# Tail of the last FFN down projection: late weight splits into xh/xl, the final LayerNorm through PSUM, and a two-part variance for the last token tile

A Trainium2 kernel in raw Bass, reviewed for correctness before it was run.

## The reference

~~~python
import jax, jax.numpy as jnp
from jax import lax
import numpy as np
D_MODEL = 1024
BATCH = 1
SEQ = 512
DEPTH = 2
N_MIXERS = 2
CONV_CH = D_MODEL
CONV_KERNEL = 31
GMLP_CHUNK = 128
GMLP_GROUPS = 8
GMLP_DFF = 2 * D_MODEL
GMLP_HALF = GMLP_DFF // 2
GMLP_GROUP_CH = GMLP_HALF // GMLP_GROUPS
FFN_HIDDEN = 2816
FFN_CONV = 3
DEEPNORM_ALPHA = (2.0 * DEPTH) ** 0.25
DEEPNORM_BETA = (8.0 * DEPTH) ** -0.25
LN_EPS = 1e-5
N_CONV_LAYERS = (DEPTH + 1) // 2
N_GMLP_LAYERS = DEPTH // 2
kernel_name = "hybrid_conformer_gmlp_deepnorm"
def layer_norm(x, g, b):
    xf = x.astype(jnp.float32)
    mu = jnp.mean(xf, axis=-1, keepdims=True)
    xc = xf - mu
    var = jnp.mean(xc * xc, axis=-1, keepdims=True)
    y = xc * lax.rsqrt(var + LN_EPS)
    return (y * g.astype(jnp.float32) + b.astype(jnp.float32)).astype(x.dtype)
def causal_depthwise_conv(x, w, b):
    k, c = w.shape
    y = lax.conv_general_dilated(
        x, w[:, None, :].astype(x.dtype), window_strides=(1,), padding=[(k - 1, 0)],
        dimension_numbers=("NWC", "WIO", "NWC"), feature_group_count=c)
    return y + b
def conformer_conv_module(x, w_in, b_in, w_dw, b_dw, ln_g, ln_b, w_out, b_out):
    h = x @ w_in + b_in
    a, gate = jnp.split(h, 2, axis=-1)
    h = a * jax.nn.sigmoid(gate)
    h = causal_depthwise_conv(h, w_dw, b_dw)
    h = jax.nn.silu(layer_norm(h, ln_g, ln_b))
    return h @ w_out + b_out
def chunked_spatial_gating(x, w_in, b_in, ln_g, ln_b, w_s, b_s, w_out, b_out):
    bsz, t, _ = x.shape
    z = jax.nn.gelu(x @ w_in + b_in, approximate=False)
    u, v = jnp.split(z, 2, axis=-1)
    v = layer_norm(v, ln_g, ln_b)
    n_chunks = t // GMLP_CHUNK
    v = v.reshape(bsz, n_chunks, GMLP_CHUNK, GMLP_GROUPS, GMLP_GROUP_CH)
    mask = jnp.tril(jnp.ones((GMLP_CHUNK, GMLP_CHUNK), dtype=bool))
    w_causal = jnp.where(mask[None], w_s, jnp.zeros((), w_s.dtype))
    s = jnp.einsum("gts,bnsgc->bntgc", w_causal, v) + b_s.T[:, :, None]
    s = s.reshape(bsz, t, GMLP_HALF)
    return (u * s) @ w_out + b_out
def conv_ffn(x, w_up, b_up, w_dw, b_dw, w_down, b_down):
    h = x @ w_up + b_up
    h = causal_depthwise_conv(h, w_dw, b_dw)
    g, val = jnp.split(h, 2, axis=-1)
    return (jax.nn.silu(g) * val) @ w_down + b_down
def setup_inputs(seed: int = 0) -> dict:
    key = jax.random.key(seed)
    ks = iter(jax.random.split(key, 32))
    def nrm(shape, std):
        return jax.random.normal(next(ks), shape, jnp.float32) * std
    def xavier_out(shape):
        fan_in, fan_out = shape[-2], shape[-1]
        return nrm(shape, DEEPNORM_BETA * (2.0 / (fan_in + fan_out)) ** 0.5)
    na, nb, d = N_CONV_LAYERS, N_GMLP_LAYERS, D_MODEL
    inp = {}
    inp["x"] = nrm((BATCH, SEQ, d), 1.0)
    inp["conv_w_in"] = nrm((na, d, 2 * CONV_CH), d ** -0.5)
    inp["conv_b_in"] = nrm((na, 2 * CONV_CH), 0.02)
    inp["conv_w_dw"] = nrm((na, CONV_KERNEL, CONV_CH), CONV_KERNEL ** -0.5)
    inp["conv_b_dw"] = nrm((na, CONV_CH), 0.02)
    inp["conv_ln_g"] = 1.0 + nrm((na, CONV_CH), 0.05)
    inp["conv_ln_b"] = nrm((na, CONV_CH), 0.02)
    inp["conv_w_out"] = xavier_out((na, CONV_CH, d))
    inp["conv_b_out"] = nrm((na, d), 0.02)
    inp["gmlp_w_in"] = nrm((nb, d, GMLP_DFF), d ** -0.5)
    inp["gmlp_b_in"] = nrm((nb, GMLP_DFF), 0.02)
    inp["gmlp_ln_g"] = 1.0 + nrm((nb, GMLP_HALF), 0.05)
    inp["gmlp_ln_b"] = nrm((nb, GMLP_HALF), 0.02)
    inp["gmlp_w_s"] = nrm((nb, GMLP_GROUPS, GMLP_CHUNK, GMLP_CHUNK), 0.5 * GMLP_CHUNK ** -0.5)
    inp["gmlp_b_s"] = 1.0 + nrm((nb, GMLP_GROUPS, GMLP_CHUNK), 0.1)
    inp["gmlp_w_out"] = xavier_out((nb, GMLP_HALF, d))
    inp["gmlp_b_out"] = nrm((nb, d), 0.02)
    inp["ffn_w_up"] = nrm((DEPTH, d, 2 * FFN_HIDDEN), d ** -0.5)
    inp["ffn_b_up"] = nrm((DEPTH, 2 * FFN_HIDDEN), 0.02)
    inp["ffn_w_dw"] = nrm((DEPTH, FFN_CONV, 2 * FFN_HIDDEN), FFN_CONV ** -0.5)
    inp["ffn_b_dw"] = nrm((DEPTH, 2 * FFN_HIDDEN), 0.02)
    inp["ffn_w_down"] = xavier_out((DEPTH, FFN_HIDDEN, d))
    inp["ffn_b_down"] = nrm((DEPTH, d), 0.02)
    inp["norm1_g"] = 1.0 + nrm((DEPTH, d), 0.05)
    inp["norm1_b"] = nrm((DEPTH, d), 0.02)
    inp["norm2_g"] = 1.0 + nrm((DEPTH, d), 0.05)
    inp["norm2_b"] = nrm((DEPTH, d), 0.02)
    return inp
def reference(x, conv_w_in, conv_b_in, conv_w_dw, conv_b_dw, conv_ln_g, conv_ln_b,
              conv_w_out, conv_b_out, gmlp_w_in, gmlp_b_in, gmlp_ln_g, gmlp_ln_b,
              gmlp_w_s, gmlp_b_s, gmlp_w_out, gmlp_b_out, ffn_w_up, ffn_b_up,
              ffn_w_dw, ffn_b_dw, ffn_w_down, ffn_b_down, norm1_g, norm1_b,
              norm2_g, norm2_b):
    for i in range(DEPTH):
        j = i // N_MIXERS
        if i % N_MIXERS == 0:
            y = conformer_conv_module(x, conv_w_in[j], conv_b_in[j], conv_w_dw[j], conv_b_dw[j],
                                      conv_ln_g[j], conv_ln_b[j], conv_w_out[j], conv_b_out[j])
        else:
            y = chunked_spatial_gating(x, gmlp_w_in[j], gmlp_b_in[j], gmlp_ln_g[j], gmlp_ln_b[j],
                                       gmlp_w_s[j], gmlp_b_s[j], gmlp_w_out[j], gmlp_b_out[j])
        x = layer_norm(DEEPNORM_ALPHA * x + y, norm1_g[i], norm1_b[i])
        y = conv_ffn(x, ffn_w_up[i], ffn_b_up[i], ffn_w_dw[i], ffn_b_dw[i],
                     ffn_w_down[i], ffn_b_down[i])
        x = layer_norm(DEEPNORM_ALPHA * x + y, norm2_g[i], norm2_b[i])
    return x
_drawn_inputs = setup_inputs
def setup_inputs(seed=0):
    import zlib
    import numpy as np
    out = dict(_drawn_inputs(seed))
    spreads = {}
    factors = {'conv_b_in': 8.0,
     'conv_b_dw': 6.127,
     'conv_ln_g': 4.127,
     'conv_ln_b': 8.0,
     'conv_b_out': 4.019,
     'gmlp_b_in': 8.0,
     'gmlp_ln_g': 8.0,
     'gmlp_ln_b': 42.643,
     'gmlp_b_out': 4.05,
     'ffn_b_up': 5.427,
     'ffn_b_dw': 5.555,
     'ffn_b_down': 2.798,
     'gmlp_b_s': 2.877}
    for name, (base, spread) in spreads.items():
        noise = np.random.default_rng([zlib.crc32(name.encode()), seed]).standard_normal(out[name].shape)
        drawn = base * np.exp(spread * noise) if base else spread * noise
        out[name] = __import__('jax').numpy.asarray(drawn.astype(out[name].dtype))
    for name, factor in factors.items():
        out[name] = (out[name] * factor).astype(out[name].dtype)
    return out
~~~

## The kernel before

This version passed the check below.

Parts that the change does not touch are left out, as marked.

~~~python
import concourse.bass as bass
from concourse import mybir
P = 128
D = 1024
SEQ = 512
DEPTH = 2
NT = SEQ // P
KD = D // P
HID = 2816
KH = HID // P
KQ = KH // 2
HALF = 512
TAPS = 31
PAD = TAPS - 1
FTAPS = 3
FPAD = FTAPS - 1
GROUPS = 8
ALPHA = (2.0 * DEPTH) ** 0.25
EPS = 1e-5
UNIT = 1024
LINE = 64
ROW = 2048
U_CONV_IN = 0
U_CONV_OUT = U_CONV_IN + 2 * KD
U_UP0 = U_CONV_OUT + KD
DOWN = 3 * KQ + (KQ + 1) // 2
U_DOWN0 = U_UP0 + 2 * KH
U_GV = U_DOWN0 + DOWN
U_GU = U_GV + KD
U_GOUT = U_GU + KD
U_UP1 = U_GOUT + KD
U_DOWN1 = U_UP1 + 2 * KH
UNITS = U_DOWN1 + DOWN
U_DOWN = (U_DOWN0, U_DOWN1)
U_UP = (U_UP0, U_UP1)
SUMMED = DOWN - KQ
RAW = 4
RING = 4
LEAD = 3
FIRST = 2
SLICE = 2
LAST = 4
FOURTH = DOWN - 3 * KQ
EARLY = (U_UP0, U_GV, U_UP1)
BEFORE_EARLY = (U_UP0 - 1, U_UP1 - 1)
IS_EARLY = [u in BEFORE_EARLY or any(e <= u < e + RING for e in EARLY) for u in range(UNITS)]
IN_RING = [u for u in range(UNITS) if not IS_EARLY[u]]
PE_TAPS = [5, 5, 5, 5, 5, 5, 8] + [20]
GP_TAPS = [9, 9, 9, 9, 9, 9, 6]
LAST_PE = [17, 20]
LAST_GP = [9, 11]
PE_FROM = [TAPS - n for n in PE_TAPS]
DV_TAPS = [TAPS - n - g for n, g in zip(PE_TAPS, GP_TAPS)]
LAST_DV = [TAPS - n - g for n, g in zip(LAST_PE, LAST_GP)]
UNIT_BANKS = 3
PRODS = 4
AT_ONCE = PRODS + 1
ZC_PARTS = [0, 1, 2, 4, 6, KD]
LAST_AT = 11
UNIT_4_AT = 10
POOL_TILES = 2
POOL_LAST = [4, 4, 4, 3]
BY_DMA = range(LEAD + 2, U_CONV_OUT + 2)
HCOLS = SEQ // 2
HALVES = [slice(0, HCOLS), slice(HCOLS, SEQ)]
HT = NT // 2
ROOT_AT = 6
HALF_AT = 2
HQ = SEQ // 2
AHEAD = 4
SUM_DMAS = [6 * len(range(j, KQ, AHEAD)) + (KQ % 2 if j == (KQ - 1) % AHEAD else 0) for j in range(AHEAD)]
GROUP = 2
ROWS_AT = 7
NG = (KQ + GROUP - 1) // GROUP
READS = 12
(R_P1, R_P2, R_P3, R_P7, R_P7L, R_P4) = range(0, READS, 2)
C_CIN_B = 0
C_CDW_W = C_CIN_B + 2 * KD
C_CDW_B = C_CDW_W + KD * TAPS
C_CLN_G = C_CDW_B + KD
C_CLN_B = C_CLN_G + KD
C_GU_B = C_CLN_B + KD
C_FUP_B = C_GU_B + KD
C_FDW_W = C_FUP_B + DEPTH * KH * 2
C_FDW_B = C_FDW_W + DEPTH * KH * 2 * FTAPS
NPAR = C_FDW_B + DEPTH * KH * 2
(R_N1G, R_N1B, R_N2G, R_N2B, R_N3G, R_N3B, R_N4G, R_N4B, R_BO1, R_BO2, R_BO3, R_BO4,
 R_GVB, R_GLG, R_GLB, R_GBS, NROW) = range(17)
def build_trunk(nc, x_tm_d, x_fm_d, weights_d, params_d, rows_d, spatial_d, out_d):
    f32 = mybir.dt.float32
    f32r = mybir.dt.float32r
    ALU = mybir.AluOpType
    ACT = mybir.ActivationFunctionType
    base = (nc.sbuf_base + 63) // 64 * 64
    at = [base]
    def place(name, shape, dt, offset=None):
        size = 4
        for n in shape[1:]:
            size *= n
        if offset is None:
            offset = at[0]
            at[0] += (size + LINE - 1) // LINE * LINE
        return nc.alloc_sbuf_tensor_at(name, shape, dt, offset=offset)
    ident = place("ident", [P, P], f32)
    half_m = place("half_m", [P, NT], f32)
    spare = place("spare", [P, NT], f32)
    stats = place("stats", [P, NT, 3, 6], f32)
    mv = place("mv", [P, NT, 2], f32)
    veps = place("veps", [P, NT], f32)
    rstd = place("rstd", [P, NT], f32)
    sums = place("sums", [P, NT, 2], f32)
    negm = place("negm", [P, NT], f32)
    sqs = place("sqs", [P, NT], f32)
    at[0] = (at[0] + ROW - 1) // ROW * ROW
    raw = place("raw", [P, RAW, UNIT], f32)
    wh = place("wh", [P, RING, UNIT], f32r)
    wl = place("wl", [P, RING, UNIT], f32r)
    xh = place("xh", [P, KD, SEQ], f32r)
    xl = place("xl", [P, KD, SEQ], f32r)
    res = place("res", [P, NT, D], f32)
    par = place("par", [P, NPAR], f32)
    brow = place("brow", [P, D], f32)
    s0 = at[0]
    at[0] += 2 * 2080 + 4 * 2048
    grow = place("grow", [P, D], f32, s0)
    brow_n = place("brow_n", [P, D], f32, s0 + 4096)
    bsrow = place("bsrow", [P, GROUPS, P], f32, s0 + 8192)
    gpad = place("gpad", [P, FPAD + SEQ], f32, s0)
    vpad = place("vpad", [P, FPAD + SEQ], f32, s0 + 2080)
# ... lines 130 to 152 left out
    CW = PAD + SEQ
# ... lines 154 to 186 left out
    summed_d = nc.dram_tensor("summed", (DEPTH, SUMMED, P, UNIT), f32, kind="Internal").ap()
    ps = nc.alloc_psum_tensor("ps", [P, 8, 512], f32)
# ... lines 189 to 244 left out
    PAD_TAPS = 2 * 2 * FTAPS
    gs = sem("gs")
    pr = sem("pr")
    h_hi = sem("h_hi")
    h_lo = sem("h_lo")
    w_copied = [sem(f"w_copied{i}") for i in range(KQ)]
    w_sum = [sem(f"w_sum{j}") for j in range(AHEAD)]
    a_sum = sem("a_sum")
    s4_sum = sem("s4_sum")
    v7_sum = sem("v7_sum")
    a_hi = sem("a_hi")
    a_lo = sem("a_lo")
    p3_end = sem("p3_end")
    u_ok = sem("u_ok")
    q_ok = sem("q_ok")
    q_add = sem("q_add")
    c_rd = sem("c_rd")
    v_ev = sem("v_ev")
    v_gelu = sem("v_gelu")
    u_gelu = sem("u_gelu")
    v_n = sem("v_n")
    v_hi = sem("v_hi")
    v_lo = sem("v_lo")
    ws_m = sem("ws_m")
    ws_hi = sem("ws_hi")
    ws_lo = sem("ws_lo")
    sp = sem("sp")
    sp_b = sem("sp_b")
    us_s = sem("us_s")
    us_hi = sem("us_hi")
    us_lo = sem("us_lo")
    blk_gv = NT
    blk_of = [0, NT - 1 - 2, 2 * NT - 1, 3 * (NT - 1) + 1 - 2]
    X0 = KD
    XC = X0 + 2 * KD
    XN = [XC + 2 * NT * (n + 1) for n in range(3)]
    SUMS = (6, 3)
    CT = 7
    FM = (4, 6)
    LAST_BANK = (5, 3)
    OWN_BANK = 2
    ROOTS = 2
    B0 = [0, 0, 4, 4]
    B1 = [4, 4, 0, 0]
    def split_at(u):
        if u in BEFORE_EARLY:
            return bh[:, :], bl[:, :]
        if IS_EARLY[u]:
            q = (u - max(e for e in EARLY if e <= u)) % RING
            return eh[q][:, :], el[q][:, :]
        q = IN_RING.index(u) % RING
        return wh[:, q, :], wl[:, q, :]
    def wait_split(eng, u):
        if u == BEFORE_EARLY[0]:
            eng.wait_ge(conv_c, KD + 1)
        elif u == BEFORE_EARLY[1]:
            eng.wait_ge(v_n, NT)
        elif u == U_GV:
            eng.wait_ge(w_used, U_GV - FOURTH)
        elif u == U_UP1:
            eng.wait_ge(sp, GROUPS)
        elif not IS_EARLY[u] and IN_RING.index(u) >= RING:
            eng.wait_ge(w_used, IN_RING[IN_RING.index(u) - RING] + 1)
    def products_before(j):
        return sum(GP_TAPS[:j])
    def adds_before(j):
        return sum(GP_TAPS[:j]) - j
    def last_products_before(h):
        return products_before(KD - 1) + sum(LAST_GP[:h])
    def last_adds_before(h):
        return adds_before(KD - 1) + sum(LAST_GP[:h]) - h
    def half_prod(m):
        return prods[:, (adds_before(KD - 1) + m // 2) % PRODS, m % 2 * HCOLS:(m % 2 + 1) * HCOLS]
    def lo_of(u):
        if u in BY_DMA:
            return lo_in[u % RAW], 16 * ((u - BY_DMA[0]) // RAW + 1)
        return w_lo, u + 1 - (len(BY_DMA) if u >= BY_DMA[0] else 0)
# ... lines 322 to 347 left out
    def _(eng):
        def load(slot, unit):
            eng.dma_start(raw[:, slot, :], source(unit)).then_inc(raw_in[slot], 16)
        def copies(layer, i):
            w1, w2 = weights_d[first_raw(layer) + i], weights_d[first_raw(layer) + KQ + i]
            to = summed_d[layer]
            eng.dma_start(to[i, :, 0:HALF], w1[:, 0:HALF]).then_inc(w_copied[i], 16)
            eng.dma_start(to[KQ + i, :, HALF:UNIT], w2[:, 0:HALF]).then_inc(w_copied[i], 16)
            eng.dma_start(to[KQ + i, :, 0:HALF], w2[:, HALF:UNIT]).then_inc(w_copied[i], 16)
        for k in range(KD):
            if k % SLICE == 0:
# ... lines 359 to 365 left out
        for u in range(RAW, 2 * RAW):
            eng.wait_ge(*lo_of(u - RAW))
            load(u - RAW, u)
            t = u - RAW
            eng.dma_start(res[:, t, :], x_tm_d[t * P:(t + 1) * P, :]).then_inc(xtm_in, 16)
        eng.dma_start(brow[:, :], rows_d[R_BO1:R_BO1 + 1, :].partition_broadcast(P)).then_inc(bo1_in, 16)
        eng.dma_start(grow[:, :], rows_d[R_N1G:R_N1G + 1, :].partition_broadcast(P)).then_inc(norm_in, 16)
        eng.dma_start(brow_n[:, :], rows_d[R_N1B:R_N1B + 1, :].partition_broadcast(P)).then_inc(norm_in, 16)
        for u in range(2 * RAW, UNITS):
            eng.wait_ge(*lo_of(u - RAW))
# ... lines 376 to 383 left out
        for t in range(NT):
            eng.wait_ge(x_ok, 3 * NT + t + 1)
            if t < NT - 1:
                eng.dma_start(out_d[t * P:(t + 1) * P, :], res[:, t, :]).then_inc(out_done, 16)
        eng.dma_start(out_d[SEQ - P:SEQ, 0:HALF], res[:, NT - 1, 0:HALF]).then_inc(out_done, 16)
        eng.wait_ge(x_ok, 4 * NT + 1)
        eng.dma_start(out_d[SEQ - P:SEQ, HALF:D], res[:, NT - 1, HALF:D]).then_inc(out_done, 16)
        eng.wait_ge(out_done, 16 * (NT + 1))
    @block.gpsimd
    def _(eng):
# ... lines 394 to 460 left out
        for t in range(NT):
            eng.dma_start(res[:, t, :], brow[:, :], accum_op=ALU.add).then_inc(res0_ok, 16)
        first, second = slice(0, HALF), slice(HALF, UNIT)
        issued = [0] * AHEAD
        def summed_weights(layer):
# ... lines 466 to 468 left out
            def turn(i):
                if issued[i % AHEAD]:
                    eng.wait_ge(w_sum[i % AHEAD], issued[i % AHEAD])
            def issue(i, out, of, accum=None):
                issued[i % AHEAD] += 16
                if accum:
# ... lines 475 to 496 left out
        def fourth_sum(to, i):
            return to[2 * KQ + i // 2, :, second if i % 2 else first]
        for t in range(NT):
            norm_root(ROOTS + t, t + 1, t)
        summed_weights(0)
        for t in range(NT):
            norm_root(ROOTS + NT + t, NT + t + 1, t)
        eng.wait_ge(gm_in, 16 * 4)
        eng.affine_select(out=wsraw[:, :, :], in_=wsraw[:, :, :], compare_op=ALU.is_ge, fill=0.0,
                          base=0, pattern=[[0, GROUPS], [1, P]], channel_multiplier=-1).then_inc(ws_m, 1)
        for t in range(NT):
            mixer_root(ROOTS + 2 * NT + t, ROOTS + t + 1, t, 1)
        for t in range(NT):
            norm_root(ROOTS + 3 * NT + t, 2 * NT + t + 1, t)
        summed_weights(1)
        for t in range(NT):
            norm_root(ROOTS + 4 * NT + t, 3 * NT + t + 1, t)
    @block.scalar
    def _(eng):
        def his(units):
            for u in units:
                if u < UNITS:
                    wait_split(eng, u)
                    eng.wait_ge(raw_in[u % RAW], loads_of(u % RAW) + u // RAW * 16)
                    eng.activation(split_at(u)[0], raw[:, u % RAW, :], ACT.Copy).then_inc(w_hi, 1)
                    if u in BY_DMA:
                        eng.activation(split_at(u)[1], raw[:, u % RAW, :], ACT.Copy, scale=-1.0).then_inc(w_neg, 1)
        def row(dst, r, s):
            eng.dma_start(dst, rows_d[r:r + 1, :].partition_broadcast(P)).then_inc(s, 16)
        def table_of(func):
            eng.activation(spare[:, :], half_m[:, :], func)
        eng.wait_ge(const_ok, 1)
        def norm_rows(n):
# ... lines 530 to 532 left out
        for k in range(KD):
# ... lines 534 to 538 left out
            eng.wait_ge(xfm_in[k], 16)
            eng.activation(xh[:, k, :], xraw[:, k, :], ACT.Copy).then_inc(x_hi, 1)
        his(range(FIRST, LEAD + 1))
        eng.wait_ge(par_in, 16)
# ... lines 543 to 555 left out
        def products(j, first, last):
            for i in range(first, last):
# ... lines 558 to 563 left out
                else:
# ... lines 565 to 567 left out
                    dst = prods[:, n % PRODS, :]
                eng.activation(dst, glu[:, j % 2, k:k + SEQ], ACT.Copy, scale=par[:, c:c + 1]).then_inc(gp_prod, 1)
        def last_products(h, first, last):
            j = KD - 1
            for i in range(first, last):
# ... lines 573 to 585 left out
                k += h * HCOLS
                eng.activation(dst, glu[:, j % 2, k:k + HCOLS], ACT.Copy, scale=par[:, c:c + 1]).then_inc(gp_prod, 1)
        def ct_out(j):
            eng.wait_ge(ct_pe, j + 1)
            eng.activation(ctm[:, :, j * P:(j + 1) * P],
                           ps[:, CT, :].rearrange("p (t n) -> p t n", t=NT), ACT.Copy).then_inc(ct_ok, 1)
        def last_ct_out(h):
            eng.wait_ge(ct_stat, h + 1)
            eng.activation(ctm[:, h * HT:(h + 1) * HT, D - P:D],
                           ps[:, CT, HALVES[h]].rearrange("p (t n) -> p t n", t=HT), ACT.Copy).then_inc(ct_ok, 1)
        def sigmoid(j):
            eng.wait_ge(w_used, 2 * j + 1)
# ... lines 598 to 668 left out
        row(brow[:, :], R_BO2, bo_in)
        def squared(n, t):
            eng.wait_ge(mean_ok, n * NT + t + 1)
            eng.activation(squares[:, :], res[:, t, :], ACT.Square, bias=negm[:, t:t + 1],
                           accum_out=sqs[:, t:t + 1]).then_inc(sq_ok, 1)
        def block_hi(n, t, q):
            eng.wait_ge(xt, 2 * (n * NT + t) + q + 1)
            eng.activation(xh[:, 4 * q:4 * q + 4, t * P:(t + 1) * P],
                           ps[:, B0[n] + 2 * (t % 2) + q, :].rearrange("p (k n) -> p k n", k=4), ACT.Copy).then_inc(x_hi, 1)
        def norm(n):
            for t in range(NT):
# ... lines 680 to 690 left out
        def ffn_up(layer, u0, bank0):
            first_tap = PAD_TAPS * (layer + 1) + 6 * KH * layer
            slot0 = IN_RING.index(u0 + RING) % RING
            def tile(i, q, ahead):
# ... lines 695 to 697 left out
                for v, (buf, signal) in enumerate(((gpad, g_in), (vpad, v_in))):
# ... lines 699 to 701 left out
                    eng.activation(buf[:, FPAD:], ps[:, bank0 + 2 * q + v, :], ACT.Identity,
                                   bias=par[:, bass.ds(c, 1)]).then_inc(signal, 1)
                    if v == 0:
                        ahead(2 * q + 1)
# ... lines 706 to 708 left out
                h, f = ((a11h, a11), (a12h, a12))[q]
                eng.activation(h[:, bass.ds(i, 1), :], f[:, bass.ds(i, 1), :], ACT.Copy).then_inc(h_hi, 1)
            for q in range(2):
                tile(0, q, lambda c: his([u0 + c + LEAD] if c else []))
            with eng.Fori(1, KH // 2) as i:
                def ahead(c):
                    slot, part = (slot0 + c + LEAD) % RING, (u0 + c + LEAD) % RAW
                    eng.wait_ge(w_used, i * 4 + (u0 + c + LEAD - RING + 1))
                    eng.wait_ge(raw_in[part], i * 16 + loads_of(part) + 16 * ((u0 + c + LEAD) // RAW))
                    eng.activation(wh[:, slot, :], raw[:, part, :], ACT.Copy).then_inc(w_hi, 1)
                for q in range(2):
                    tile(i, q, ahead)
        def ffn_down(layer, n, u0, rows):
            def hi_of(to, of, g):
                eng.activation(to[:, group(g), :], of[:, group(g), :], ACT.Copy).then_inc(a_hi, 1)
            for i in range(3 * KQ):
                his([u0 + LEAD + i])
                if i == ROWS_AT:
                    rows()
                if i == KQ:
                    eng.wait_ge(c_rd, READS * layer + R_P1 + 2)
                    eng.activation(p16[:, :, :], ps[:, B0[n]:B0[n] + 2, :], ACT.Copy).then_inc(u_ok, 1)
                g, odd = divmod(i - 2, 2)
                if 0 <= g < NG and not odd:
                    eng.wait_ge(w_used, u0 + group(g).stop)
                    if g == 0:
                        eng.wait_ge(a_sum, 2 * KQ * (layer + 1))
                    hi_of(n5h, n5, g)
                    hi_of(s2h, s2, g)
                g, odd = divmod(i - KQ - 2, 2)
                if 0 <= g < NG and not odd:
                    eng.wait_ge(s4_sum, layer * NG + g + 1)
                    hi_of(s4h, s4, g)
                    eng.wait_ge(w_used, u0 + KQ + group(g).stop)
                    eng.wait_ge(v7_sum, layer * NG + g + 1)
                    hi_of(v7h, v7, g)
                g, odd = divmod(i - 2 * KQ, 2)
                if 0 <= g < NG and not odd:
                    hi_of(a22h, a22, g)
            his([u0 + 3 * KQ + 3])
            squared(n, 0)
            his([u0 + 3 * KQ + 4])
            eng.wait_ge(sq_ok, n * NT + 1)
            squared(n, 1)
            his([u0 + 3 * KQ + 5])
            if n < 3:
                his([U_GV, U_GV + 1])
                block_hi(n, 0, 0)
                block_hi(n, 0, 1)
                his([U_GV + 2, U_GV + 3])
            squared(n, 2)
            if n < 3:
                block_hi(n, 1, 0)
                block_hi(n, 1, 1)
            if n == 3:
                eng.wait_ge(sq_ok, n * NT + 3)
            squared(n, 3)
            if n < 3:
                for t in (2, 3):
                    block_hi(n, t, 0)
                    block_hi(n, t, 1)
        norm(0)
        ffn_up(0, U_UP0, 4)
        def first_rows():
            eng.wait_ge(res_ok, NT)
            row(brow[:, :], R_BO3, bo_in)
            norm_rows(1)
        eng.wait_ge(h_lo, KH)
        ffn_down(0, 1, U_DOWN0, first_rows)
        eng.wait_ge(w_used, U_GV)
        row(gvrow[:, :], R_GVB, gv_in)
        row(glg[:, :], R_GLG, gm_in)
        eng.wait_ge(x_ok, 2 * NT)
        eng.dma_start(wsraw[:, :, :], spatial_d).then_inc(gm_in, 16)
        row(bsrow[:, :, :].rearrange("p g t -> p (g t)"), R_GBS, gm_in)
        norm_rows(2)
        for h in range(2):
            for t in range(NT):
                eng.wait_ge(v_ev, h * NT + t + 1)
                eng.activation(vtm[:, t, h * HALF:(h + 1) * HALF], vtm[:, t, h * HALF:(h + 1) * HALF], ACT.Gelu).then_inc(v_gelu, 1)
                if h == 0:
                    his([U_GV + 4 + t])
# ... lines 791 to 794 left out
        eng.wait_ge(ws_m, 1)
        eng.activation(wsh[:, :, :], wsraw[:, :, :], ACT.Copy).then_inc(ws_hi, 1)
        def gelu_u(j):
            eng.wait_ge(w_used, U_GU + j + 1)
            eng.activation(uu[:, j, :], ps[:, 4 + j % 4, :], ACT.Gelu, bias=par[:, C_GU_B + j:C_GU_B + j + 1]).then_inc(u_gelu, 1)
        for j in range(KD - 1):
            gelu_u(j)
            his([U_GU + 4 + j])
            if j < NT:
                eng.wait_ge(v_n, j + 1)
                eng.activation(vh[:, j, :], vtm[:, j, :], ACT.Copy).then_inc(v_hi, 1)
        eng.wait_ge(res_ok, 2 * NT)
        row(brow[:, :], R_BO4, bo_in)
        for g in range(GROUPS):
            eng.wait_ge(us_s, g + 1)
            if g == 0:
                eng.wait_ge(w_used, U_GU + KD)
            eng.activation(xh[:, g, :], uu[:, g, :], ACT.Copy).then_inc(us_hi, 1)
            if g == 0:
                gelu_u(KD - 1)
# ... lines 815 to 824 left out
    def _(eng):
        def los(units):
            for u in units:
                if u < UNITS:
                    wait_split(eng, u)
                    eng.wait_ge(w_hi, u + 1)
                    h, l = split_at(u)
                    eng.tensor_tensor(l, raw[:, u % RAW, :], h.bitcast(f32), ALU.subtract).then_inc(w_lo, 1)
        seq = [0]
        def stat(ins):
# ... lines 835 to 840 left out
        for k in range(KD):
# ... lines 842 to 849 left out
            eng.wait_ge(x_hi, k + 1)
            eng.tensor_tensor(xl[:, k, :], xraw[:, k, :], xh[:, k, :].bitcast(f32), ALU.subtract).then_inc(x_lo, 1)
        eng.wait_ge(par_in, 16)
        n = stat(eng.tensor_copy(dwh[:, :], par[:, C_CDW_W:C_CDW_W + KD * TAPS]))
# ... lines 854 to 1003 left out
        def second_half(n, t, u_end):
# ... lines 1005 to 1010 left out
            if t == 0:
                eng.wait_ge(norm_in, 32 * (n + 1))
            eng.wait_ge(mean_ok, n * NT + t + 1)
            eng.scalar_tensor_tensor(out=scaled[:, :], in0=res[:, t, :], scalar=negm[:, t:t + 1], in1=grow[:, :],
                                     op0=ALU.add, op1=ALU.mult).then_inc(nrm, 1)
            if n < 3 and t > 0:
                block_lo(n, t - 1)
            eng.wait_ge(nrm, n * NT + t + 1)
            eng.wait_ge(rstd_ok, ROOTS + n * NT + t + 1 + (NT if n >= 2 else 0))
            last = n == 3 and t == NT - 1
            for c in ((slice(0, HALF), slice(HALF, D)) if last else (slice(0, D),)):
                eng.scalar_tensor_tensor(out=res[:, t, c], in0=scaled[:, c], scalar=rstd[:, t:t + 1], in1=brow_n[:, c],
                                         op0=ALU.mult, op1=ALU.add).then_inc(x_ok, 1)
        def block_lo(n, t):
            for q in range(2):
                eng.wait_ge(x_hi, XC + n * 2 * NT + 2 * t + q + 1)
                eng.tensor_tensor(xl[:, 4 * q:4 * q + 4, t * P:(t + 1) * P],
                                  ps[:, B0[n] + 2 * (t % 2) + q, :].rearrange("p (k n) -> p k n", k=4),
                                  xh[:, 4 * q:4 * q + 4, t * P:(t + 1) * P].bitcast(f32), ALU.subtract).then_inc(x_lo, 1)
        def norm(n, u_end):
            for t in range(NT):
# ... lines 1032 to 1036 left out
        def residual(n):
            eng.wait_ge(bo_in, 16 * n)
            for t in range(NT):
                eng.scalar_tensor_tensor(out=res[:, t, :], in0=res[:, t, :], scalar=ALPHA, in1=brow[:, :],
                                         op0=ALU.mult, op1=ALU.add).then_inc(res_ok, 1)
        def ffn_up(layer, u0):
            slot0 = IN_RING.index(u0 + RING) % RING
            first_tap = PAD_TAPS * (layer + 1) + 6 * KH * layer
            eng.wait_ge(x_ok, (2 * layer + 1) * NT)
            eng.memset(gpad[:, 0:FPAD], 0.0).then_inc(tap, PAD_TAPS // 2)
            eng.memset(vpad[:, 0:FPAD], 0.0).then_inc(tap, PAD_TAPS // 2)
            eng.wait_ge(tap, first_tap)
            def tile(i, q, ahead):
# ... lines 1050 to 1052 left out
                for v, (buf, sums_v, signal) in enumerate(((gpad, gacc, g_in), (vpad, vacc, v_in))):
                    eng.wait_ge(signal, pair + (layer * KH + 1))
                    cb = pair * 2 + (C_FDW_B + 2 * KH * layer + v)
                    for k in range(FTAPS):
                        cw = pair * (2 * FTAPS) + (C_FDW_W + FTAPS * (2 * KH * layer + v) + FTAPS - 1 - k)
                        off = FPAD - k
                        if k == 0:
                            eng.tensor_scalar(sums_v[:, :], buf[:, off:off + SEQ], par[:, bass.ds(cw, 1)], par[:, bass.ds(cb, 1)],
                                              ALU.mult, ALU.add).then_inc(tap, 1)
                        else:
                            eng.wait_ge(tap, i * 12 + (done + 3 * v + k))
                            eng.scalar_tensor_tensor(out=sums_v[:, :], in0=buf[:, off:off + SEQ], scalar=par[:, bass.ds(cw, 1)],
                                                     in1=sums_v[:, :], op0=ALU.mult, op1=ALU.add).then_inc(tap, 1)
                eng.wait_ge(tap, i * 12 + (done + 6))
                eng.wait_ge(gs, pair + (layer * KH + 1))
                both = made[:, 2:5:2, bass.ds(i, 1), :] if q == 0 else made[:, 5:8:2, bass.ds(i, 1), :]
                eng.tensor_tensor(both.rearrange("p s o n -> p s (o n)"), gacc[:, :].rearrange("p (s n) -> p s n", s=2),
                                  vacc[:, :].rearrange("p (s n) -> p s n", s=2), ALU.mult).then_inc(pr, 1)
                ahead(2 * q + 1)
                eng.wait_ge(h_hi, pair + (layer * KH + 1))
                h, l, f = ((a11h, a11l, a11), (a12h, a12l, a12))[q]
                if q == 1:
                    eng.tensor_tensor(n5[:, bass.ds(i, 1), :], a21[:, bass.ds(i, 1), :], a22[:, bass.ds(i, 1), :],
                                      ALU.subtract).then_inc(a_sum, 1)
                eng.tensor_tensor(l[:, bass.ds(i, 1), :], f[:, bass.ds(i, 1), :], h[:, bass.ds(i, 1), :].bitcast(f32),
                                  ALU.subtract).then_inc(h_lo, 1)
                if q == 1:
                    eng.wait_ge(a_sum, i * 2 + (2 * KQ * layer + 1))
                    eng.tensor_tensor(s2[:, bass.ds(i, 1), :], n5[:, bass.ds(i, 1), :], a11[:, bass.ds(i, 1), :],
                                      ALU.subtract).then_inc(a_sum, 1)
            for q in range(2):
                tile(0, q, lambda c: los([u0 + c + LEAD] if c else []))
            residual(2 * layer + 1)
            with eng.Fori(1, KH // 2) as i:
                def ahead(c):
                    slot, part = (slot0 + c + LEAD) % RING, (u0 + c + LEAD) % RAW
                    eng.wait_ge(w_hi, i * 4 + (u0 + c + LEAD + 1))
                    eng.tensor_tensor(wl[:, slot, :], raw[:, part, :], wh[:, slot, :].bitcast(f32), ALU.subtract).then_inc(w_lo, 1)
                for q in range(2):
                    tile(i, q, ahead)
        def mean_of(n, t):
            eng.tensor_scalar(negm[:, t:t + 1], sums[:, t, 0:1], sums[:, t, 1:2], -1.0 / D, ALU.add, ALU.mult).then_inc(mean_ok, 1)
        def centred(n, t):
            if t == 0:
                eng.wait_ge(norm_in, 32 * (n + 1))
            else:
                eng.wait_ge(x_ok, n * NT + t)
            eng.wait_ge(mean_ok, n * NT + t + 1)
            eng.scalar_tensor_tensor(out=scaled[:, :], in0=res[:, t, :], scalar=negm[:, t:t + 1], in1=grow[:, :],
                                     op0=ALU.add, op1=ALU.mult).then_inc(nrm, 1)
        def normed(n, t):
            eng.wait_ge(nrm, n * NT + t + 1)
            eng.wait_ge(rstd_ok, ROOTS + n * NT + t + 1 + (NT if n >= 2 else 0))
            last = n == 3 and t == NT - 1
            for c in ((slice(0, HALF), slice(HALF, D)) if last else (slice(0, D),)):
                eng.scalar_tensor_tensor(out=res[:, t, c], in0=scaled[:, c], scalar=rstd[:, t:t + 1], in1=brow_n[:, c],
                                         op0=ALU.mult, op1=ALU.add).then_inc(x_ok, 1)
        def ffn_down(layer, n, u0):
            p1, p2, p5, p6, p3, p7, p4 = products_at(n)
            read = READS * layer
            def add(t, h, bank, sign, whole=False):
                part = res[:, t, h * HALF:(h + 1) * HALF]
                eng.scalar_tensor_tensor(out=part, in0=ps[:, bank, :], scalar=sign, in1=part, op0=ALU.mult, op1=ALU.add,
                                         accum_out=sums[:, t, h:h + 1] if whole else None).then_inc(c_rd, 1)
            def shared_sum(t):
                r12, r22 = res[:, t, HALF:D], res[:, NT // 2 + t, HALF:D]
                r21 = res[:, NT // 2 + t, 0:HALF]
                eng.tensor_tensor(r12, r12, p165[t][:, :], ALU.subtract).then_inc(q_add, 1)
                eng.tensor_tensor(r22, r22, p165[t][:, :], ALU.subtract).then_inc(q_add, 1)
                eng.tensor_tensor(r21, r21, p16[:, t, :], ALU.add).then_inc(q_add, 1)
            def lo_of_part(to, of, high, g, at):
                eng.wait_ge(a_hi, at + 1)
                eng.tensor_tensor(to[:, group(g), :], of[:, group(g), :], high[:, group(g), :].bitcast(f32),
                                  ALU.subtract).then_inc(a_lo, 1)
            for i in range(3 * KQ):
                if i == KQ:
                    eng.wait_ge(w_used, u0 + KQ)
                    add(0, 0, p1, 1.0)
                    add(1, 0, p1 + 1, 1.0)
                if i == 3 * KQ - 1:
                    eng.wait_ge(p3_end, layer + 1)
                    eng.wait_ge(q_add, 6 * (layer + 1))
                    add(0, 1, p3, 1.0, True)
                    add(1, 1, p3 + 1, 1.0, True)
                    eng.wait_ge(c_rd, read + R_P3 + 1)
                    mean_of(n, 0)
                    eng.wait_ge(c_rd, read + R_P3 + 2)
                    mean_of(n, 1)
                los([u0 + LEAD + i])
                if i == KQ:
                    eng.wait_ge(c_rd, read + R_P1 + 2)
                    add(0, 0, p2, 1.0, True)
                    add(1, 0, p2 + 1, 1.0, True)
                if i == 2 * KQ:
                    eng.wait_ge(w_used, u0 + 2 * KQ)
                    eng.wait_ge(u_ok, layer + 1)
                    for t in range(NT // 2):
                        eng.tensor_tensor(p16[:, t, :], ps[:, p6 + t, :], p16[:, t, :], ALU.add).then_inc(q_ok, 1)
                        eng.wait_ge(q_ok, 4 * layer + 2 * t + 1)
                        eng.tensor_tensor(p165[t][:, :], p16[:, t, :], ps[:, p5 + t, :], ALU.subtract).then_inc(q_ok, 1)
                g, odd = divmod(i - 3, 2)
                if 0 <= g < NG and not odd:
                    lo_of_part(n5l, n5, n5h, g, first_parts(layer, g))
                    lo_of_part(s2l, s2, s2h, g, first_parts(layer, g) + 1)
# ... lines 1157 to 1163 left out
                if 0 <= g < NG and not odd:
                    lo_of_part(s4l, s4, s4h, g, later_parts(layer, g))
                    lo_of_part(v7l, v7, v7h, g, later_parts(layer, g) + 1)
                t, odd = divmod(i - 2 * KQ - 1, 2)
                if 0 <= t < NT // 2 and not odd:
                    eng.wait_ge(q_ok, 4 * layer + 2 * t + 2)
                    shared_sum(t)
                g, odd = divmod(i - 2 * KQ, 2)
                if 0 <= g < NG and not odd:
                    lo_of_part(a22l, a22, a22h, g, last_parts(layer, g))
            eng.wait_ge(w_used, u0 + 3 * KQ)
            add(2, 1, p7, 1.0, True)
            add(3, 1, p7 + 1, 1.0, True)
            add(2, 0, p7, -1.0)
            add(3, 0, p7 + 1, -1.0)
            los([u0 + 3 * KQ + 3])
            centred(n, 0)
            los([u0 + 3 * KQ + 4])
            normed(n, 0)
            los([u0 + 3 * KQ + 5])
            centred(n, 1)
            if n < 3:
                normed(n, 1)
                los([U_GV, U_GV + 1])
                block_lo(n, 0)
                los([U_GV + 2])
            eng.wait_ge(blk, blk_of[n] + 3)
            eng.wait_ge(c_rd, read + R_P7L + 1)
            add(2, 0, p4, 1.0, True)
            eng.wait_ge(c_rd, read + R_P4 + 1)
            mean_of(n, 2)
            if n == 3:
                normed(n, 1)
            centred(n, 2)
            if n < 3:
                los([U_GV + 3])
                block_lo(n, 1)
            normed(n, 2)
            eng.wait_ge(w_used, u0 + DOWN)
            add(3, 0, p4 + 1, 1.0, True)
            eng.wait_ge(c_rd, read + R_P4 + 2)
            mean_of(n, 3)
            centred(n, 3)
            normed(n, 3)
            if n < 3:
                block_lo(n, 2)
                block_lo(n, 3)
        first_halves(0, U_CONV_OUT + 4)
        norm(0, U_UP0)
        ffn_up(0, U_UP0)
        ffn_down(0, 1, U_DOWN0)
        eng.wait_ge(gv_in, 16)
        for h in range(2):
            for t in range(NT):
                if h == 0 and t < NT - 1:
                    eng.wait_ge(blk, blk_gv + t + 1)
                else:
                    eng.wait_ge(w_used, U_GV + 4 * (h + 1))
                cols = slice(h * HALF, (h + 1) * HALF)
                eng.tensor_tensor(vtm[:, t, cols], ps[:, 4 - 4 * h + t, :], gvrow[:, cols], ALU.add).then_inc(v_ev, 1)
                if h == 0:
                    los([U_GV + 4 + t])
# ... lines 1226 to 1239 left out
        for t in range(NT):
            eng.wait_ge(var_ok, ROOTS + t + 1)
            k = stat(eng.scalar_tensor_tensor(out=vtm[:, t, :], in0=vtm[:, t, :], scalar=mv[:, t, 0:1], in1=glg[:, :],
                                              op0=ALU.subtract, op1=ALU.mult))
            eng.wait_ge(st_ok, k)
            eng.wait_ge(rstd_ok, ROOTS + 2 * NT + t + 1)
            eng.scalar_tensor_tensor(out=vtm[:, t, :], in0=vtm[:, t, :], scalar=rstd[:, t:t + 1], in1=glb[:, :],
                                     op0=ALU.mult, op1=ALU.add).then_inc(v_n, 1)
            los([U_GU + 4 + t])
            eng.wait_ge(v_hi, t + 1)
            eng.tensor_tensor(vl[:, t, :], vtm[:, t, :], vh[:, t, :].bitcast(f32), ALU.subtract).then_inc(v_lo, 1)
            if t == 0:
                eng.wait_ge(ws_hi, 1)
                eng.tensor_tensor(wsl[:, :, :], wsraw[:, :, :], wsh[:, :, :].bitcast(f32), ALU.subtract).then_inc(ws_lo, 1)
        def gated(g):
            eng.wait_ge(sp, g + 1)
            bias = bsrow[:, g:g + 1, :].broadcast_to([P, NT, P])
            s_g = ps[:, g % 4, :].rearrange("p (n t) -> p n t", n=NT)
            eng.tensor_tensor(s_g, s_g, bias, ALU.add).then_inc(sp_b, 1)
            eng.wait_ge(sp_b, g + 1)
            eng.wait_ge(u_gelu, g + 1)
            eng.tensor_tensor(uu[:, g, :], ps[:, g % 4, :], uu[:, g, :], ALU.mult).then_inc(us_s, 1)
        los(range(U_GU + 8, U_GU + 10))
        gated(0)
        gated(1)
        los([U_GU + 10])
        for g in range(GROUPS):
            eng.wait_ge(us_hi, g + 1)
            eng.tensor_tensor(xl[:, g, :], uu[:, g, :], xh[:, g, :].bitcast(f32), ALU.subtract).then_inc(us_lo, 1)
            if g + 2 < GROUPS:
                gated(g + 2)
# ... lines 1271 to 1280 left out
    def _(eng):
        def up(w, bank, cols=slice(0, SEQ), tiles=range(KD)):
            w_h, w_l = w
            for k in tiles:
# ... lines 1285 to 1596 left out
def kernel(**inputs):
# ... lines 1598 to 1640 left out
    args = [nc.dram_tensor(k, v.shape, mybir.dt.from_np(v.dtype), kind="ExternalInput").ap() for k, v in arrays.items()]
    out = nc.dram_tensor("d_out", (SEQ, D), mybir.dt.float32, kind="ExternalOutput").ap()
# ... lines 1643 to 1646 left out
~~~

## The change

The change shortens the end of the kernel, where the last FFN's fourth product meets the final LayerNorm. The last four weight units are split into `xh`/`xl`, which are idle after the last up projection, so they no longer wait for ring slots. The scale row and the centred tiles of the last norm move to free PSUM banks, with two alternating pairs, so that one tile can be centred before the previous one is normalised. For the last token tile, the second half is squared early about its own mean, and the variance is corrected afterwards by the squared gap to the full mean.

~~~diff
--- before.py
+++ after.py
@@ -44,8 +44,9 @@
 EARLY = (U_UP0, U_GV, U_UP1)
 BEFORE_EARLY = (U_UP0 - 1, U_UP1 - 1)
 IS_EARLY = [u in BEFORE_EARLY or any(e <= u < e + RING for e in EARLY) for u in range(UNITS)]
 IN_RING = [u for u in range(UNITS) if not IS_EARLY[u]]
+LATE = UNITS - 4
 PE_TAPS = [5, 5, 5, 5, 5, 5, 8] + [20]
 GP_TAPS = [9, 9, 9, 9, 9, 9, 6]
 LAST_PE = [17, 20]
 LAST_GP = [9, 11]
@@ -110,8 +111,10 @@
     rstd = place("rstd", [P, NT], f32)
     sums = place("sums", [P, NT, 2], f32)
     negm = place("negm", [P, NT], f32)
     sqs = place("sqs", [P, NT], f32)
+    lastv = place("lastv", [P, 5], f32)
+    shift, sq_half, eps_half, gap, eps_gap = [lastv[:, i:i + 1] for i in range(5)]
     at[0] = (at[0] + ROW - 1) // ROW * ROW
     raw = place("raw", [P, RAW, UNIT], f32)
     wh = place("wh", [P, RING, UNIT], f32r)
     wl = place("wl", [P, RING, UNIT], f32r)
@@ -258,8 +261,11 @@
     u_ok = sem("u_ok")
     q_ok = sem("q_ok")
     q_add = sem("q_add")
     c_rd = sem("c_rd")
+    grow_ok = sem("grow_ok")
+    last_v = sem("last_v")
+    half_sq = sem("half_sq")
     v_ev = sem("v_ev")
     v_gelu = sem("v_gelu")
     u_gelu = sem("u_gelu")
     v_n = sem("v_n")
@@ -283,16 +289,20 @@
     FM = (4, 6)
     LAST_BANK = (5, 3)
     OWN_BANK = 2
     ROOTS = 2
+    LAST_SCALED, GROW_BANK = (4, 6, 4, 6), 0
     B0 = [0, 0, 4, 4]
     B1 = [4, 4, 0, 0]
     def split_at(u):
         if u in BEFORE_EARLY:
             return bh[:, :], bl[:, :]
         if IS_EARLY[u]:
             q = (u - max(e for e in EARLY if e <= u)) % RING
             return eh[q][:, :], el[q][:, :]
+        if u >= LATE:
+            k = slice(2 * (u - LATE), 2 * (u - LATE) + 2)
+            return xh[:, k, :].rearrange("p k n -> p (k n)"), xl[:, k, :].rearrange("p k n -> p (k n)")
         q = IN_RING.index(u) % RING
         return wh[:, q, :], wl[:, q, :]
     def wait_split(eng, u):
         if u == BEFORE_EARLY[0]:
@@ -302,8 +312,10 @@
         elif u == U_GV:
             eng.wait_ge(w_used, U_GV - FOURTH)
         elif u == U_UP1:
             eng.wait_ge(sp, GROUPS)
+        elif u >= LATE:
+            eng.wait_ge(w_used, U_DOWN1)
         elif not IS_EARLY[u] and IN_RING.index(u) >= RING:
             eng.wait_ge(w_used, IN_RING[IN_RING.index(u) - RING] + 1)
     def products_before(j):
         return sum(GP_TAPS[:j])
@@ -508,10 +520,15 @@
             mixer_root(ROOTS + 2 * NT + t, ROOTS + t + 1, t, 1)
         for t in range(NT):
             norm_root(ROOTS + 3 * NT + t, 2 * NT + t + 1, t)
         summed_weights(1)
-        for t in range(NT):
+        for t in range(NT - 1):
             norm_root(ROOTS + 4 * NT + t, 3 * NT + t + 1, t)
+        eng.wait_ge(last_v, 4)
+        eng.wait_ge(sq_ok, 4 * NT)
+        t, k = NT - 1, ROOTS + 5 * NT - 1
+        eng.tensor_scalar(veps[:, t:t + 1], sqs[:, t:t + 1], 1.0 / D, eps_gap, ALU.mult, ALU.subtract).then_inc(eps_ok, 1)
+        root(k, t, 1)
     @block.scalar
     def _(eng):
         def his(units):
             for u in units:
@@ -744,27 +761,41 @@
                     hi_of(v7h, v7, g)
                 g, odd = divmod(i - 2 * KQ, 2)
                 if 0 <= g < NG and not odd:
                     hi_of(a22h, a22, g)
+            if n == 3:
+                eng.wait_ge(norm_in, 32 * 4)
+                eng.wait_ge(q_ok, 4 * DEPTH)
+                eng.activation(ps[:, GROW_BANK:GROW_BANK + 2, :], grow[:, :].rearrange("p (b n) -> p b n", b=2),
+                               ACT.Copy).then_inc(grow_ok, 1)
             his([u0 + 3 * KQ + 3])
+            if n == 3:
+                his([u0 + 3 * KQ + 4, u0 + 3 * KQ + 5])
             squared(n, 0)
-            his([u0 + 3 * KQ + 4])
+            if n < 3:
+                his([u0 + 3 * KQ + 4])
             eng.wait_ge(sq_ok, n * NT + 1)
             squared(n, 1)
-            his([u0 + 3 * KQ + 5])
             if n < 3:
+                his([u0 + 3 * KQ + 5])
                 his([U_GV, U_GV + 1])
                 block_hi(n, 0, 0)
                 block_hi(n, 0, 1)
                 his([U_GV + 2, U_GV + 3])
+            else:
+                t = NT - 1
+                eng.wait_ge(last_v, 1)
+                eng.activation(squares[:, HALF:D], res[:, t, HALF:D], ACT.Square, bias=shift, accum_out=sq_half).then_inc(half_sq, 1)
             squared(n, 2)
             if n < 3:
                 block_hi(n, 1, 0)
                 block_hi(n, 1, 1)
             if n == 3:
-                eng.wait_ge(sq_ok, n * NT + 3)
-            squared(n, 3)
+                eng.wait_ge(c_rd, READS * layer + R_P4 + 2)
+                eng.activation(squares[:, 0:HALF], res[:, t, 0:HALF], ACT.Square, bias=shift,
+                               accum_out=sqs[:, t:t + 1]).then_inc(sq_ok, 1)
             if n < 3:
+                squared(n, 3)
                 for t in (2, 3):
                     block_hi(n, t, 0)
                     block_hi(n, t, 1)
         norm(0)
@@ -1091,22 +1122,33 @@
                 for q in range(2):
                     tile(i, q, ahead)
         def mean_of(n, t):
             eng.tensor_scalar(negm[:, t:t + 1], sums[:, t, 0:1], sums[:, t, 1:2], -1.0 / D, ALU.add, ALU.mult).then_inc(mean_ok, 1)
+        def scaled_of(n, t, c):
+            if n < 3:
+                return scaled[:, c]
+            b = LAST_SCALED[t]
+            return ps[:, b:b + 2, :].rearrange("p b n -> p (b n)")[:, c]
         def centred(n, t):
             if t == 0:
                 eng.wait_ge(norm_in, 32 * (n + 1))
-            else:
+            elif n < 3:
                 eng.wait_ge(x_ok, n * NT + t)
+            elif t >= 2:
+                eng.wait_ge(x_ok, n * NT + t - 1)
+            g = grow[:, :]
+            if n == 3:
+                eng.wait_ge(grow_ok, 1)
+                g = ps[:, GROW_BANK:GROW_BANK + 2, :].rearrange("p b n -> p (b n)")
             eng.wait_ge(mean_ok, n * NT + t + 1)
-            eng.scalar_tensor_tensor(out=scaled[:, :], in0=res[:, t, :], scalar=negm[:, t:t + 1], in1=grow[:, :],
+            eng.scalar_tensor_tensor(out=scaled_of(n, t, slice(0, D)), in0=res[:, t, :], scalar=negm[:, t:t + 1], in1=g,
                                      op0=ALU.add, op1=ALU.mult).then_inc(nrm, 1)
         def normed(n, t):
             eng.wait_ge(nrm, n * NT + t + 1)
             eng.wait_ge(rstd_ok, ROOTS + n * NT + t + 1 + (NT if n >= 2 else 0))
             last = n == 3 and t == NT - 1
             for c in ((slice(0, HALF), slice(HALF, D)) if last else (slice(0, D),)):
-                eng.scalar_tensor_tensor(out=res[:, t, c], in0=scaled[:, c], scalar=rstd[:, t:t + 1], in1=brow_n[:, c],
+                eng.scalar_tensor_tensor(out=res[:, t, c], in0=scaled_of(n, t, c), scalar=rstd[:, t:t + 1], in1=brow_n[:, c],
                                          op0=ALU.mult, op1=ALU.add).then_inc(x_ok, 1)
         def ffn_down(layer, n, u0):
             p1, p2, p5, p6, p3, p7, p4 = products_at(n)
             read = READS * layer
@@ -1129,17 +1171,22 @@
                     eng.wait_ge(w_used, u0 + KQ)
                     add(0, 0, p1, 1.0)
                     add(1, 0, p1 + 1, 1.0)
                 if i == 3 * KQ - 1:
+                    if n == 3:
+                        los([u0 + LEAD + i])
                     eng.wait_ge(p3_end, layer + 1)
                     eng.wait_ge(q_add, 6 * (layer + 1))
                     add(0, 1, p3, 1.0, True)
                     add(1, 1, p3 + 1, 1.0, True)
                     eng.wait_ge(c_rd, read + R_P3 + 1)
                     mean_of(n, 0)
                     eng.wait_ge(c_rd, read + R_P3 + 2)
                     mean_of(n, 1)
-                los([u0 + LEAD + i])
+                if n < 3 or i < 3 * KQ - 1:
+                    los([u0 + LEAD + i])
+                else:
+                    los([u0 + LEAD + i + 1])
                 if i == KQ:
                     eng.wait_ge(c_rd, read + R_P1 + 2)
                     add(0, 0, p2, 1.0, True)
                     add(1, 0, p2 + 1, 1.0, True)
@@ -1175,40 +1222,65 @@
             add(2, 1, p7, 1.0, True)
             add(3, 1, p7 + 1, 1.0, True)
             add(2, 0, p7, -1.0)
             add(3, 0, p7 + 1, -1.0)
+            if n == 3:
+                eng.wait_ge(c_rd, read + R_P7 + 2)
+                eng.tensor_scalar(shift, sums[:, NT - 1, 1:2], -1.0 / HALF, None, ALU.mult).then_inc(last_v, 1)
+                centred(n, 0)
+                los([u0 + 3 * KQ + 4])
+                normed(n, 0)
+                los([u0 + 3 * KQ + 5])
+                centred(n, 1)
+                eng.wait_ge(blk, blk_of[n] + 3)
+                eng.wait_ge(c_rd, read + R_P7L + 1)
+                add(2, 0, p4, 1.0, True)
+                eng.wait_ge(c_rd, read + R_P4 + 1)
+                mean_of(n, 2)
+                eng.wait_ge(half_sq, 1)
+                eng.tensor_scalar(eps_half, sq_half, 1.0 / D, EPS, ALU.mult, ALU.add).then_inc(last_v, 1)
+                centred(n, 2)
+                normed(n, 1)
+                normed(n, 2)
+                eng.wait_ge(w_used, u0 + DOWN)
+                add(3, 0, p4 + 1, 1.0, True)
+                eng.wait_ge(c_rd, read + R_P4 + 2)
+                mean_of(n, 3)
+                eng.wait_ge(mean_ok, n * NT + 4)
+                eng.tensor_scalar(gap, shift, negm[:, NT - 1:NT], None, ALU.subtract).then_inc(last_v, 1)
+                eng.wait_ge(last_v, 3)
+                eng.scalar_tensor_tensor(out=eps_gap, in0=gap, scalar=gap, in1=eps_half, op0=ALU.mult,
+                                         op1=ALU.subtract).then_inc(last_v, 1)
+                centred(n, 3)
+                normed(n, 3)
+                return
             los([u0 + 3 * KQ + 3])
             centred(n, 0)
             los([u0 + 3 * KQ + 4])
             normed(n, 0)
             los([u0 + 3 * KQ + 5])
             centred(n, 1)
-            if n < 3:
-                normed(n, 1)
-                los([U_GV, U_GV + 1])
-                block_lo(n, 0)
-                los([U_GV + 2])
+            normed(n, 1)
+            los([U_GV, U_GV + 1])
+            block_lo(n, 0)
+            los([U_GV + 2])
             eng.wait_ge(blk, blk_of[n] + 3)
             eng.wait_ge(c_rd, read + R_P7L + 1)
             add(2, 0, p4, 1.0, True)
             eng.wait_ge(c_rd, read + R_P4 + 1)
             mean_of(n, 2)
-            if n == 3:
-                normed(n, 1)
             centred(n, 2)
-            if n < 3:
-                los([U_GV + 3])
-                block_lo(n, 1)
+            los([U_GV + 3])
+            block_lo(n, 1)
             normed(n, 2)
             eng.wait_ge(w_used, u0 + DOWN)
             add(3, 0, p4 + 1, 1.0, True)
             eng.wait_ge(c_rd, read + R_P4 + 2)
             mean_of(n, 3)
             centred(n, 3)
             normed(n, 3)
-            if n < 3:
-                block_lo(n, 2)
-                block_lo(n, 3)
+            block_lo(n, 2)
+            block_lo(n, 3)
         first_halves(0, U_CONV_OUT + 4)
         norm(0, U_UP0)
         ffn_up(0, U_UP0)
         ffn_down(0, 1, U_DOWN0)
~~~

## The check

The check is the build for the chip, then a run in the instruction-level simulator with its race detector on. The run must end, and the outputs must be finite and agree with the reference within bounds. The ways it can end:

A. it passes
B. a data race: two accesses to the same memory (SBUF, PSUM or DRAM) that nothing orders, a PSUM bank conflict among them
C. a semaphore race: a wait that different increments can meet, or an increment or clear that is not ordered with a wait and can change what the wait sees
D. deadlock or hang: instructions wait on each other for ever, whether the build finds the cycle, the simulator stops, or the run times out
E. NaN or inf turns up in an output or on the way
F. wrong values: finite, but they differ from the reference by more than the check allows
G. a read of memory that was never written or still holds another tile's data, or an access out of bounds
H. the build refuses the kernel: no space, an operand or instruction that the hardware rules do not allow, or a check of the builder such as low-precision accumulation
I. the chip stops the program with an error

## The review, before the run

**Late units.** `LATE` = 210, so units 210..213 go to `xh`/`xl`. Their readers, the up matmuls, end at unit 174, and `eng.wait_ge(w_used, U_DOWN1)` (175) covers them. ACT and DVE both go through `split_at`. The PE code is not shown and must do the same. Anything else that lived in `xh` earlier in the down projection (`p16`, say) would be ordered through `los(206)`, the reload of raw, and `raw_in`.

**Deadlock.** DVE now does `los(211)` inside trip i=32. It needs ACT's `his(211)`, which sits behind the scale-row copy. That copy waits `norm_in` 128 and `q_ok` 8, and DVE signalled `q_ok` at i=22. Raw loads for 211..213 need `los` 207..209, which are earlier trips. `half_sq` needs only `last_v` 1 and earlier ACT work. No cycle found.

**Counts.** Layer 1's `c_rd` base is 12. The wait for 20 covers `add(3,1,...)` before `shift`, and 24 covers the final add. `last_v` goes 1..4 from DVE only. `sq_ok` still ends at 16, and the root index 21 is unchanged.

**Numerics.** `veps` = (sqs + sq_half)/D + EPS − gap², with gap = shift − negm. This is the right shifted variance.

**PSUM.** Each `scalar_tensor_tensor` has at most one PSUM input, and the outputs are fp32. Banks 0 and 1 are rewritten after `q_ok` 8. Banks 4..7 hold `scaled` after the p3/p7 reads. Reuse for t=2 and t=3 waits `x_ok` 13 and 14, which match `normed` 0 and 1. p4 must lie in banks 2 and 3, and that placement is not shown.

**The `squares` scratch, least trusted.** Every Square on ACT writes this one buffer. The old code ordered each rewrite:
- 0 to 1: the explicit `eng.wait_ge(sq_ok, n * NT + 1)`.
- 1 to 2: `his(213)` stood after `squared(3,1)`. DVE's `los(213)` waited for it, and `mean_of(3,2)` came later, so `mean_ok` 15 implied that square 1 had finished.
- 2 to 3: the explicit `sq_ok` 15.

Such waits on ACT's own completions show that program order on one engine does not count as ordering here. The Trainium skill's page on the VectorE likewise says the DRAIN after every op does not make a same-engine read-after-write safe.

In the new code `his([u0 + 3 * KQ + 4, u0 + 3 * KQ + 5])` comes before `squared(n, 0)`, so the 1-to-2 chain is gone. After `squared(3,1)` ACT waits only `eng.wait_ge(last_v, 1)`. DVE raises that after `w_used` 208 and the p7 adds, none of which depend on `squared(3,1)`. The next activation then writes `squares[:, HALF:D]`, which overlaps the full-width write of square 1.

The same holds one step on. `squared(n, 2)` waits `mean_ok` 15. DVE issues `mean_of(n, 2)` before `eng.wait_ge(half_sq, 1)`, and before `normed(n, 1)`, which would have carried `sq_ok` 14. So the full-width write of square 2 is ordered after neither the half square nor square 1.

The last write, to `squares[:, 0:HALF]`, is safe. `c_rd` 24 follows `normed(n, 2)`, whose root waited `sq_ok` 15.

**A second exposure.** `his(211)` used to wait `w_used` 208 before `squared(3,0)`, and now it waits 175. If `squares` shares space with phase-3 operands, which is not shown, the tail of p7 could still be reading there. `mean_ok` 13 rests on `p3_end`, not on the end of phase 3.

The scratch contents are never read, so the values would survive. The detector should still object to the unordered overlapping writes.

Chances: A 20, B 68, C 2, D 3, E 1, F 2, G 1, H 3, I 0.

Forecast: B

## The result

The version failed with a data race.

~~~text
RaceCondition: Single-core race (core 0)
WRITE(squares_108) without proper synchronization with prior op WRITE(squares_108) which is Activation instruction #763, but this WRITE is only synchronized with Activation instructions through #762.
Prior Instruction I-2666 : ACT Activation wait:S[mean_ok]>=14 out=[dt.float32@squares_108_set:[[1024, 128], [1, 1024]], dt.float32@sqs_58_set+1:[[4, 128], [1, 1]]] in=[dt.float32@res_65_set+1024:[[4096, 128], [1, 1024]], dt.float32@negm_57_set+1:[[4, 128], [1, 1]], 1, 0] func=ActivationFunctionType.Square  update:S[sq_ok]++1
Current Instruction I-2668 : ACT Activation wait:S[last_v]>=1 out=[dt.float32@squares_108_set+512:[[1024, 128], [1, 512]], dt.float32@lastv_59_set+1:[[5, 128], [1, 1]]] in=[dt.float32@res_65_set+3584:[[4096, 128], [1, 512]], dt.float32@lastv_59_set:[[5, 128], [1, 1]], 1, 0] func=ActivationFunctionType.Square  update:S[half_sq]++1
~~~

## The repair

A later version passed the same check. Against the failing version:

~~~diff
--- before.py
+++ after.py
@@ -777,25 +777,28 @@
             squared(n, 1)
             if n < 3:
                 his([u0 + 3 * KQ + 5])
                 his([U_GV, U_GV + 1])
                 block_hi(n, 0, 0)
                 block_hi(n, 0, 1)
                 his([U_GV + 2, U_GV + 3])
             else:
                 t = NT - 1
+                eng.wait_ge(sq_ok, n * NT + 2)
                 eng.wait_ge(last_v, 1)
                 eng.activation(squares[:, HALF:D], res[:, t, HALF:D], ACT.Square, bias=shift, accum_out=sq_half).then_inc(half_sq, 1)
+                eng.wait_ge(half_sq, 1)
             squared(n, 2)
             if n < 3:
                 block_hi(n, 1, 0)
                 block_hi(n, 1, 1)
             if n == 3:
+                eng.wait_ge(sq_ok, n * NT + 3)
                 eng.wait_ge(c_rd, READS * layer + R_P4 + 2)
                 eng.activation(squares[:, 0:HALF], res[:, t, 0:HALF], ACT.Square, bias=shift,
                                accum_out=sqs[:, t:t + 1]).then_inc(sq_ok, 1)
             if n < 3:
                 squared(n, 3)
                 for t in (2, 3):
                     block_hi(n, t, 0)
                     block_hi(n, t, 1)
         norm(0)
~~~

## Which parts matter

Each of these was run through the same check:

- only the part of the repair at lines 786 to 788 (from `eng.wait_ge(last_v, 1)`) of the failing version: passed the check
- only the part of the repair at lines 793 to 793 (from `eng.wait_ge(c_rd, READS * layer + R_P4 + 2)`) of the failing version: failed with a data race, as before

## Why

The fault lies in the order of writes to the scratch `squares` on ACT. In the last norm (n = 3, NT = 4) three Squares of row tiles follow one another in code order, with no other activation between them:

- `squared(n, 0)` waits for `mean_ok` 13 and raises `sq_ok` to 13.
- `eng.wait_ge(sq_ok, n * NT + 1)` waits for 13, and then `squared(n, 1)` waits for `mean_ok` 14. It writes all 1024 columns.
- `eng.wait_ge(last_v, 1)` comes next, and then the half Square writes `squares[:, HALF:D]`.

The message matches this. The prior write has `mean_ok` >= 14, reads `res` at +1024 and writes `sqs` at +1, so it is `squared(3, 1)`. The current write is at `squares` +512 with 512 columns. It reads `res` at +3584 = 3 * 1024 + 512 and raises `half_sq`. The two share columns 512 to 1023.

The tool says ACT is known complete only through #762, with #763 the prior write. That fits: the wait for `sq_ok` 13 covers `squared(3, 0)`, and nothing covers `squared(3, 1)`. `last_v` 1 comes from DVE's `shift`, which follows the wait for `w_used` 208, the four p7 adds and the wait for `c_rd` 20. None of these depends on `squared(3, 1)`.

Before the change, unit 213 was split by `his([u0 + 3 * KQ + 5])` after `squared(n, 1)`. DVE's `los` waited for that split and came before `mean_of(n, 2)`. So `mean_ok` 15 carried the completion of square 1 to square 2. The change moved units 212 and 213 ahead of `squared(n, 0)`, which broke that chain, and put a new overlapping write in the gap.

By reading, square 2 was exposed as well. `squared(n, 2)` waits for `mean_ok` 15, and DVE issues that `mean_of` before `eng.wait_ge(half_sq, 1)` and before `normed(n, 1)`. The tool stopped at the first race, so no message shows this one.

In the repair, `eng.wait_ge(sq_ok, n * NT + 2)` waits for 14, which is the completion of square 1, and orders the reported pair. `eng.wait_ge(half_sq, 1)` before `squared(n, 2)` orders square 2 after the half Square. These two lines alone passed the check. They are real orderings: square 1 finishes before the half Square begins, and the half Square finishes before square 2 begins. So they cure the hazard and do not merely hide it.

The third line, `eng.wait_ge(sq_ok, n * NT + 3)`, is not needed for the check. Alone it failed as before, since it stands after the reported write. Without it the other two lines pass. The reason by reading is that `c_rd` 24 comes after DVE's `normed(n, 2)`, whose wait for `rstd_ok` 21 should rest on `sq_ok` 15. The body of `norm_root` is not printed, so that last link is inferred.

The evidence does not settle whether either of the first two waits would pass by itself. By reading, `sq_ok` 14 alone leaves square 2 against the half Square open, and `half_sq` alone leaves the reported pair open. Neither case was run.

## On a chip

In the code shown only the checker has cause to object: nothing printed reads `squares`, and the results used go to separate columns through `accum_out` (`sqs` +1 and `sq_half`). The Trainium skill's PSUM page adds that the ScalarE queue is strictly first in, first out, though that does not promise that one write has landed before the next begins. No chip run is shown.

## The review in hindsight

The review was right in both letter and place. The deciding step was to ask, for each consecutive pair of Squares, what had ordered them in the old code, and to find that the 1-to-2 order came only through `his` of unit 213 and DVE's `los`. It then checked that DVE raises `last_v` 1 after `w_used` 208 and the p7 adds, "none of which depend on `squared(3,1)`", and so named the pair that the tool reported.

It also called the final write to `squares[:, 0:HALF]` safe. The run of the first repair part alone, without the wait for `sq_ok` 15, agrees with that.

Its extra suspicion under "A second exposure" was not borne out. The repair leaves that place alone and the later version passed. The review had marked it as resting on a placement that was not shown. Its claim about square 2 is sound by reading, but no run isolates it.

## What to carry to other kernels

When an instruction is moved earlier, list what its position used to order, including chains through another engine such as a weight split that a later wait happened to carry. A scratch output that nobody reads still needs its successive writes ordered under the race detector, even when they are all on ACT. When a new write is put between two existing ones, check it against both neighbours. Check also that the semaphore it waits on is raised after the earlier write completes.
